# A change to a kernel

A Trainium2 kernel in raw Bass for eight cores. Each change is traced through the code before it is run; then its result is given, and at the end why.

## The inputs

From the reference program:

~~~python
D_MODEL = 1024
BATCH = 1
SEQ = 256
DEPTH = 2
CHUNK = 64
N_MIXERS = 2
EPS = 1e-6
NEG_INF = -1e30
SG_BLOCK = 128
SG_GROUPS = 8
SG_HALF = 3 * D_MODEL
SG_GROUP_DIM = SG_HALF // SG_GROUPS
ATT_HEADS = 16
ATT_KV_HEADS = 4
ATT_HEAD_DIM = 64
ATT_GROUP = ATT_HEADS // ATT_KV_HEADS
WINDOW = 128
W_CHUNKS = WINDOW // CHUNK
BAND = W_CHUNKS * CHUNK
REL_BUCKETS = 32
REL_MAX_DIST = 128
PEER_HEADS = 8
PEER_NKEYS = 128
PEER_EXPERTS = PEER_NKEYS * PEER_NKEYS
PEER_TOPK = 16
PEER_DK = 256
PEER_DK_HALF = PEER_DK // 2
PEER_TOKEN_BLOCK = 128
N_A_LAYERS = (DEPTH + 1) // 2
N_B_LAYERS = DEPTH // 2
kernel_name = "hybrid_gmlp_swa_sink_peer"
_drawn_inputs = setup_inputs
def setup_inputs(seed: int = 0) -> dict:
    key = jax.random.key(seed)
    ks = iter(jax.random.split(key, 32))
    def nrm(shape, scale):
        return jax.random.normal(next(ks), shape, jnp.float32) * scale
    D = D_MODEL
    qkv_w = (ATT_HEADS + 2 * ATT_KV_HEADS) * ATT_HEAD_DIM
    return {
        "x": nrm((BATCH, SEQ, D), 1.0),
        "rel_bias": nrm((REL_BUCKETS, ATT_HEADS), 0.5),
        "norm_mix_g": 1.0 + nrm((DEPTH, D), 0.02),
        "norm_ffn_g": 1.0 + nrm((DEPTH, D), 0.02),
        "norm_out_g": 1.0 + nrm((D,), 0.02),
        "sg_w_in": nrm((N_A_LAYERS, D, 2 * SG_HALF), D ** -0.5),
        "sg_b_in": nrm((N_A_LAYERS, 2 * SG_HALF), 0.02),
        "sg_ln_g": 1.0 + nrm((N_A_LAYERS, SG_HALF), 0.02),
        "sg_ln_b": nrm((N_A_LAYERS, SG_HALF), 0.02),
        "sg_w_s": nrm((N_A_LAYERS, SG_GROUPS, SG_BLOCK, SG_BLOCK), SG_BLOCK ** -0.5),
        "sg_b_s": 1.0 + nrm((N_A_LAYERS, SG_GROUPS, SG_BLOCK), 0.02),
        "sg_w_out": nrm((N_A_LAYERS, SG_HALF, D), SG_HALF ** -0.5),
        "sg_b_out": nrm((N_A_LAYERS, D), 0.02),
        "att_w_qkv": nrm((N_B_LAYERS, D, qkv_w), D ** -0.5),
        "att_b_qkv": nrm((N_B_LAYERS, qkv_w), 0.02),
        "att_sinks": nrm((N_B_LAYERS, ATT_HEADS), 0.5),
        "att_w_o": nrm((N_B_LAYERS, ATT_HEADS * ATT_HEAD_DIM, D), (ATT_HEADS * ATT_HEAD_DIM) ** -0.5),
        "att_b_o": nrm((N_B_LAYERS, D), 0.02),
        "peer_w_query": nrm((DEPTH, D, PEER_HEADS * PEER_DK), D ** -0.5),
        "peer_b_query": nrm((DEPTH, PEER_HEADS * PEER_DK), 0.02),
        "peer_sub_keys": nrm((DEPTH, PEER_HEADS, 2, PEER_NKEYS, PEER_DK_HALF), PEER_DK_HALF ** -0.5),
        "peer_u": nrm((DEPTH, PEER_EXPERTS, D), D ** -0.5),
        "peer_v": nrm((DEPTH, PEER_EXPERTS, D), PEER_TOPK ** -0.5),
    }
def setup_inputs(seed=0):
    import zlib
    import numpy as np
    out = dict(_drawn_inputs(seed))
    spreads = {}
    factors = {'norm_ffn_g': 7.975,
     'norm_out_g': 23.535,
     'sg_ln_g': 9.944,
     'sg_ln_b': 10.501,
     'sg_b_s': 8.764,
     'att_b_qkv': 17.845,
     'att_sinks': 23.055,
     'att_b_o': 15.491,
     'peer_b_query': 8.075,
     'sg_b_out': 4.469,
     'rel_bias': 4.946}
    for name, (base, spread) in spreads.items():
        noise = np.random.default_rng([zlib.crc32(name.encode()), seed]).standard_normal(out[name].shape)
        drawn = base * np.exp(spread * noise) if base else spread * noise
        out[name] = __import__('jax').numpy.asarray(drawn.astype(out[name].dtype))
    for name, factor in factors.items():
        out[name] = (out[name] * factor).astype(out[name].dtype)
    return out
~~~

## The kernel

This version passes the check below. Parts that the changes do not touch are left out, as marked.

~~~python
from contextlib import ExitStack
import concourse.bass as bass
from concourse import mybir
F32 = mybir.dt.float32
F32R = mybir.dt.float32r
U32 = mybir.dt.uint32
ACT = mybir.ActivationFunctionType
ALU = mybir.AluOpType
AX = mybir.AxisListType
CORES = 8
P = 128
D = 1024
T = 256
CHUNK = 64
OWN = CHUNK
COPIES = P // OWN
DC = D // P
HALF = 512
HALVES = D // HALF
HALF_BLOCKS = HALF // P
SG = 3072
# ... lines 22 to 31 left out
HEAD_DIM = 64
KV_HEADS = 4
BUCKETS = 32
PEER_HEADS = 8
KEYS = 128
EXPERTS = KEYS * KEYS
TOPK = 16
# ... lines 39 to 41 left out
DONE = 16
PER_GROUP = 4
AT_V = 0
AT_U = AT_V + PER_GROUP * V_GROUPS
AT_OUT = AT_U + PER_GROUP * V_GROUPS
AT_Q = [AT_OUT + SG // P, 0]
PER_HEAD = 2
HEAD_COLS = 2 * P
AT_AQ = AT_Q[0] + PER_HEAD * PEER_HEADS
AT_KV = AT_AQ + DC
AT_WO = AT_KV + PER_GROUP
# ... lines 53 to 59 stand in the diff
EXT_AFTER = 3
# ... lines 61 to 63 left out
DIAGS = 4
GB = 3
SCORED = 4
# ... lines 67 to 69 left out
QUARTER = D // COPIES
SLOTS = [PEER_HEADS * TOPK, PEER_HEADS * TOPK // COPIES]
# ... lines 72 to 74 left out
AQ_COLS = D // COPIES
PAIRS = AQ_COLS // P
LOGITS = COPIES * PAIRS
OWN_CHUNKS = DC // 2
# ... lines 79 to 83 left out
QUERY_AT = {2: 1, 3: 6, 4: 11, 5: 16, 6: 21, 7: 33}
# ... lines 85 to 93 stand in the diff
    def __init__(self, eng, sem):
        self.eng, self.sem, self.n = eng, sem, 0
    def add(self, ins):
        ins.then_inc(self.sem, 1)
        self.n += 1
    def wait(self, but=0):
        self.eng.wait_ge(self.sem, self.n - but)
    def link(self, ins):
        self.add(ins)
        self.wait()
def build(nc, a, out):
    with ExitStack() as ctx:
        def sem(name):
            return ctx.enter_context(nc.semaphore(name))
# ... lines 108 to 115 left out
        def take(name, shape, dtype=F32):
            t = at(name, shape, dtype, cursor[0])
            cursor[0] += size(shape)
            return t
# ... lines 120 to 130 left out
        KB = 1024
        raw = take("raw", [P, RAW, D])
        x = take("x_sb", [P, D])
        h = take("h_sb", [P, D])
        gain = take("gain", [P, D])
        ident = take("ident", [P, P])
        token_sum = take("token_sum", [P, P])
# ... lines 138 to 140 left out
        q_bias = take("q_bias", [P, 2, 2 * PEER_HEADS])
        iota = take("iota", [P, TOPK])
        ones = take("ones", [P, 1])
        eps = take("eps", [P, 1])
        diag = take("diag", [P, DIAGS, P])
        bias_hl = take("bias_hl", [2 * BIAS_ROWS, HALF], F32R)
        expert = take("expert", [P, PEER_HEADS * TOPK], U32)
        expert_uv = take("expert_uv", [P, SPLIT, 2], U32)
        gate = take("gate", [P, PEER_HEADS * TOPK])
        gate_sum = take("gate_sum", [P, PEER_HEADS])
        dot = take("dot", [P, SLOTS[0]])
        act_v = take("act_v", [P, SLOTS[0]])
        ssq = take("ssq", [P, 6, HALVES])
        ssum = take("ssum", [P, 6])
        std = take("std", [P, 6])
        rstd = take("rstd", [P, 6])
        rstd_own = take("rstd_own", [P, 1])
# ... lines 158 to 166 left out
        bs = take("bs", [P, SG_GROUPS])
# ... lines 168 to 174 stand in the diff
        hT, kv_bias, out_bias_q, gain_q = within(
            h0, h0 + 11 * KB, ("hT", [P, DC, P], F32), ("kv_bias", [P, HALF], F32), ("out_bias_q", [P, QUARTER], F32),
# ... lines 177 to 179 left out
        keys, = within(w0, w0 + 8 * KB, ("keys", [P, 2 * PEER_HEADS, KEYS], F32))
# ... lines 181 to 185 left out
        work, cand, rest, spare, top_v, top_i, cand_v, cand_i, cand_ij, idx_ab, copies, aq_bias = within(
# ... lines 187 to 193 left out
        scores, q_sb, qT, mask = within(g0, g0 + 9 * KB, ("scores", [P, SCORED, 2, KEYS], F32), ("q_sb", [P, 2, HEAD_COLS], F32),
# ... lines 195 to 206 left out
        kv_sb, kT, aq_sb, aqT, probs, probsT = within(
            e0, e0 + 16 * KB, ("kv_sb", [P, HALF], F32), ("kT", [P, 2, P], F32), ("aq_sb", [P, AQ_COLS], F32),
            ("aqT", [P, PAIRS, P], F32), ("probs", [P, LOGITS, P], F32), ("probsT", [P, LOGITS, P], F32))
        attT, xq, xg = within(e1 - 8 * KB, e1, ("attT", [P, DC, OWN], F32), ("xq", [P, QUARTER], F32),
                              ("xg", [P, QUARTER], F32))
        top, neg_top, total, sink_e = (take(n, [P, LOGITS]) for n in ("top", "neg_top", "total", "sink_e"))
# ... lines 213 to 229 stand in the diff
        (ident_in, token_sum_in, gain_in, bias_rows_in, const_in, ws_rows_in, ws_in, keys_in,
         att_bias_in, att_rows_in, y_out) = (
            sem(n) for n in (
# ... lines 233 to 267 left out
        def _(sp):
            sp.dma_start(x[:], a["x_win"]).then_inc(x_in[0], DONE)
# ... lines 270 to 276 stand in the diff
                            bias_rows_in, DONE)
                    sp.dma_start(token_sum[:], a["token_sum"]).then_inc(token_sum_in, DONE)
                held = n - RAW
                if AT_U <= held < SPLITS:
# ... lines 281 to 292 stand in the diff
        @block.gpsimd
        def _(pool):
# ... lines 295 to 306 left out
            def gather(layer, s):
# ... lines 308 to 314 left out
                if s >= UV:
                    pool.wait_ge(slot_done, n - UV + 1)
                elif layer == 1 and n % UV == UV - 1:
                    pool.wait_ge(own_mm, HALVES)
                pool.indirect_dma_start(uv[:, n % UV, :], None, a[f"experts{layer}"], bass.IndirectOffsetOnAxis(
                    expert[:, s:s + 1], 0), bounds_check=EXPERTS - 1, oob_is_err=False).then_inc(uv_in[n % UV], DONE)
            pool.memset(ones[:], 1.0).then_inc(consts_set, 1)
            pool.memset(eps[:], EPS).then_inc(consts_set, 1)
# ... lines 323 to 329 stand in the diff
            pool.dma_start(ws_rows[:], a["ws_rows"]).then_inc(ws_rows_in, DONE)
            pool.dma_start(gain[:], a["ffn0"].partition_broadcast(P)).then_inc(gain_in, DONE)
# ... lines 332 to 337 left out
            pool.dma_start(keys[:], a["keys"][0]).then_inc(keys_in, DONE)
            pool.wait_ge(x_added, HALVES)
            for to, name in ((copies, "copies"), (aq_bias, "aq_bias"), (out_bias_q, "out_bias_q"), (kv_bias, "kv_bias"),
                             (gain_q, "gain_q")):
                pool.dma_start(to[:], a[name]).then_inc(att_rows_in, DONE)
            for to, name in ((att_bias, "rel_bias"), (mask, "mask")):
                pool.dma_start(to[:], a[name]).then_inc(att_bias_in, DONE)
# ... lines 345 to 352 stand in the diff
        @block.scalar
        def _(act):
            def split_hi(n):
                if n >= SPLITS:
                    return
                act.wait_ge(raw_in[n % RAW], DONE * (n // RAW + 1))
# ... lines 359 to 361 left out
            def norm_stats(k, n_added):
                for half in range(HALVES):
                    act.wait_ge(x_added, n_added + half + 1)
                    nc.scalar.activation(h[:, half_cut(half)], x[:, half_cut(half)], ACT.Square,
                                         accum_out=ssq[:, k, half:half + 1]).then_inc(ssq_done, 1)
            def norm_root(k, n_sum):
                act.wait_ge(ssum_done, n_sum)
                nc.scalar.activation(std[:, k:k + 1], ssum[:, k:k + 1], ACT.Sqrt, scale=1.0 / D,
                                     bias=eps[:]).then_inc(std_done, 1)
# ... lines 371 to 387 left out
            def query_scored(u):
                act.wait_ge(score_mm, u + 1)
                if u >= SCORED:
                    act.wait_ge(unit_done, u - SCORED + 1)
                nc.scalar.activation(scores[:, u % SCORED, :, :].rearrange("p m n -> p (m n)"),
                                     ps[:, u % 2, 0:2 * KEYS], ACT.Copy).then_inc(score_done, 1)
# ... lines 394 to 457 left out
            for i in range(PER_GROUP * V_GROUPS):
# ... lines 459 to 470 left out
                if i == 11:
                    act.wait_ge(v_rstd_done, 1)
                    nc.scalar.activation(v_ext[:], v_ext[:], ACT.Identity, scale=v_rstd[:, 1:2],
                                         bias=ext_shift[:]).then_inc(v_hat_done, 1)
# ... lines 475 to 483 left out
            norm_root(N_FFN0, 2)
# ... lines 485 to 491 stand in the diff
            gate_exp(0, 0)
# ... lines 493 to 498 left out
            nc.scalar.activation(aqT[:].rearrange("p i t -> p (i t)"), ps[:, 7, 0:AQ_COLS], ACT.Copy).then_inc(
# ... lines 500 to 511 stand in the diff
                nc.scalar.activation(probsT[:, e * PAIRS:(e + 1) * PAIRS, :].rearrange("p j t -> p (j t)"),
                                     ps[:, (4, 6)[e], :], ACT.Copy).then_inc(probsT_done, 1)
            act.wait_ge(pv_mm, 1)
            nc.scalar.activation(attT[:, 0:4, :].rearrange("p m t -> p (m t)"), ps[:, 5, 0:4 * OWN],
                                 ACT.Copy).then_inc(attT_done, 1)
# ... lines 517 to 523 stand in the diff
                act.wait_ge(pe_done, AT_Q[1] + OWN_CHUNKS * (u + 1))
                if u >= 2:
                    act.wait_ge(qT_mm, PEER_HEADS + u - 1)
                nc.scalar.activation(q_sb[:, u % 2, :], ps[:, (5, 0)[u % 2], 0:HEAD_COLS], ACT.Copy).then_inc(q_done, 1)
            def own_query_scored(u):
                act.wait_ge(score_mm, PEER_HEADS + u + 1)
                nc.scalar.activation(scores[:, u, :, :].rearrange("p m n -> p (m n)"), ps[:, 2, u % 2 * 2 * KEYS:(u % 2 + 1) * 2 * KEYS],
                                     ACT.Copy).then_inc(score_done, 1)
            def own_h(half):
                act.wait_ge(own_mm, half + 1)
# ... lines 534 to 540 stand in the diff
            own_query_out(1)
            own_query_scored(1)
            gate_exp(1, 0)
            experts(1)
            nc.scalar.preload_act_table(ACT.Sqrt)
            act.wait_ge(slot_done, sum(SLOTS))
# ... lines 547 to 553 stand in the diff
            seq = Count(dve, dve_seq)
            def split_lo(n):
# ... lines 556 to 558 left out
                nc.vector.tensor_tensor(w_lo[:, n % RING, :], raw[:, n % RAW, :], w_hi[:, n % RING, :].bitcast(F32),
                                        ALU.subtract).then_inc(lo_done, 1)
# ... lines 561 to 609 left out
            def find_indices(k0, k1, among=TOPK):
                seq.wait()
                shape = [P, 2, k1 - k0, among]
                to = work[:, :, k0:k1, 0:among]
                seq.link(nc.vector.tensor_tensor(
                    to, cand_ij[:, :, k0:k1].unsqueeze(3).broadcast_to(shape),
                    iota[:, 0:among].unsqueeze(1).unsqueeze(1).broadcast_to(shape), ALU.is_equal))
                seq.add(nc.vector.tensor_tensor(to, to, top_i[:, :, 0:among].unsqueeze(2).broadcast_to(shape), ALU.mult))
# ... lines 618 to 632 stand in the diff
                        seq.wait(but=1)
                        seq.add(nc.vector.max_index(top_i[:, p, 0:8], top_v[:, p, 0:8], s_of[p]))
                    if known:
# ... lines 636 to 642 stand in the diff
                            grid.rearrange("p (i j) -> p i j", j=8), top_v[:, 0, 0:8].unsqueeze(2).broadcast_to([P, 8, 8]),
# ... lines 644 to 677 left out
                else:
                    seq.link(find_experts(u, 8 if known else 0, TOPK))
                    nc.vector.scalar_tensor_tensor(
                        expert_uv[:], expert[:, SLOTS[layer] - SPLIT:SLOTS[layer]].unsqueeze(2).broadcast_to([P, SPLIT, 2]),
                        2.0, iota[:, 0:2].unsqueeze(1).broadcast_to([P, SPLIT, 2]), ALU.mult, ALU.add).then_inc(unit_done, 1)
            def unit_gate(layer, u):
# ... lines 684 to 699 stand in the diff
                    if s >= SLOTS[layer] - SPLIT:
                        dve.wait_ge(last_u_in[s - SLOTS[layer] + SPLIT], DONE * (layer + 1))
                    else:
                        dve.wait_ge(uv_in[r], DONE * lap)
                    if s0 + s:
# ... lines 705 to 712 stand in the diff
                            if s == at_slot + OWN_TURNED:
# ... lines 714 to 719 left out
                    if layer == 0 and s == BIAS_MASK_AT:
# ... lines 721 to 727 stand in the diff
            dve.wait_ge(ssq_done, HALVES)
            nc.vector.tensor_tensor(ssum[:, N_WIN:N_WIN + 1], ssq[:, N_WIN, 0:1], ssq[:, N_WIN, 1:2],
# ... lines 730 to 753 left out
            for c in range(DC):
                at_col = c % HALF_BLOCKS * P + c // HALF_BLOCKS * EXT
                ins = nc.vector.scalar_tensor_tensor(hT_ext[:, c, :], ps[:, 2, at_col:at_col + EXT], gain_cols[:, 0, c:c + 1],
# ... lines 757 to 841 left out
            for half in range(HALVES):
                nc.vector.scalar_tensor_tensor(h[:, half_cut(half)], x[:, half_cut(half)], rstd[:, N_FFN0:N_FFN0 + 1],
                                               gain[:, half_cut(half)], ALU.mult, ALU.mult).then_inc(h_done, 1)
# ... lines 845 to 848 left out
            evict_hT(N_MIX1, 6)
            norm_rstd(N_MIX1, 3)
# ... lines 851 to 883 stand in the diff
                gain_cols[:, N_FFN1 - N_FFN0 + 1, :].rearrange("p (j c) -> p c j", c=PAIRS).unsqueeze(3).broadcast_to(
                    [P, PAIRS, COPIES, OWN]), ALU.mult).then_inc(hT_done, 1)
            dve.wait_ge(gain_in, 2 * DONE)
            nc.vector.tensor_tensor(xg[:], xq[:], gain[:, 0:QUARTER], ALU.mult).then_inc(xg_done, 1)
            norm_rstd(N_FFN1, 0)
            rstd_on_diagonal(N_FFN1)
            def own_query_turned(u):
                dve.wait_ge(qT_mm, PEER_HEADS + u + 1)
                if u >= 2:
# ... lines 893 to 899 stand in the diff
            for part in range(UNIT_PARTS):
                unit_part(1, 0, part)
# ... lines 902 to 908 left out
        def _(pe):
            def three(to, l_hi, l_lo, r_hi, r_lo, start, stop):
                nc.tensor.matmul(to, l_hi, r_hi, start=start, stop=False)
                nc.tensor.matmul(to, l_hi, r_lo, start=False, stop=False)
                return nc.tensor.matmul(to, l_lo, r_hi, start=False, stop=stop)
            def add_bias(to, row, start=False):
# ... lines 915 to 921 stand in the diff
                    c = 2 * q + i
# ... lines 923 to 948 left out
            def quarters(n, bank, l, start, stop):
                chunk_in(n)
                for j in range(COPIES):
                    mm = nc.tensor.matmul(ps[j * OWN:(j + 1) * OWN, bank, 0:QUARTER], l,
                                          raw[:, n % RAW, j * QUARTER:(j + 1) * QUARTER], start=start, stop=stop,
                                          skip_group_check=True)
                mm.then_inc(pe_done, 1)
# ... lines 956 to 965 left out
            def turn(bank, of):
                for m in range(of.shape[1] // P):
                    mm = nc.tensor.matmul(ps[:, bank, m * P:(m + 1) * P], of[:, m * P:(m + 1) * P], rstd_diag[:],
                                          start=True, stop=True, skip_group_check=True)
                mm.then_inc(qT_mm, 1)
            def query_turn(u):
# ... lines 972 to 976 left out
                turn(4 + u % 2, q_sb[:, u % 2, 0:HEAD_COLS])
            def query_score(u):
# ... lines 979 to 986 stand in the diff
                mm.then_inc(score_mm, 1)
            def query1():
                def products(u):
                    if u >= 2:
                        pe.wait_ge(q_done, PEER_HEADS + u - 1)
                    for c in range(DC):
# ... lines 993 to 995 left out
                        for j in range(COPIES):
                            at_col = c % 2 * HALF + j * HEAD_COLS
                            mm = nc.tensor.matmul(ps[j * OWN:(j + 1) * OWN, (5, 0)[u % 2], 0:HEAD_COLS],
                                                  own_hT[:, c % PAIRS, c // PAIRS, :],
                                                  raw[:, n % RAW, at_col:at_col + HEAD_COLS], start=c == 0, stop=c == DC - 1,
                                                  skip_group_check=True)
                        if c % 2:
                            mm.then_inc(pe_done, 1)
# ... lines 1004 to 1020 stand in the diff
                            at_col = (u % 2 * 2 + m) * KEYS
                            mm = nc.tensor.matmul(ps[rows, 2, at_col:at_col + KEYS], qT[:, u % 2, m, rows],
                                                  keys[:, 2 * (UNITS[1] * g + u) + m, :], start=True, stop=True,
                                                  skip_group_check=True)
                    mm.then_inc(score_mm, 1)
                def whole(half):
                    pe.wait_ge(xg_done, 1)
# ... lines 1028 to 1038 stand in the diff
                turn_own(1)
                score_own(1)
                return products, turn_own, score_own
            def experts(layer):
                s0 = SLOT0[layer]
                for s in range(SLOTS[layer]):
# ... lines 1045 to 1055 left out
                    else:
                        for j in range(COPIES):
                            mm = nc.tensor.matmul(ps[j * OWN:(j + 1) * OWN, OWN_ACC, 0:QUARTER], diag[:, at_diag, 0:OWN],
# ... lines 1059 to 1064 stand in the diff
                            if 0 <= after < DC // A_SLOT:
                                for c in range(A_SLOT * after, A_SLOT * (after + 1)):
# ... lines 1067 to 1206 left out
            for c in range(4, DC):
                query_product(1, c)
# ... lines 1209 to 1225 stand in the diff
                at_col = c % 2 * HALF + piece * (HALF // 2)
                return nc.tensor.matmul(ps[:, bank, 0:HALF // 2], hT[:, c, :], raw[:, n % RAW, at_col:at_col + HALF // 2],
# ... lines 1228 to 1237 left out
            for c in range(DC):
# ... lines 1239 to 1246 left out
                if c == 3:
                    pe.wait_ge(aqT_done, 1)
                    pe.wait_ge(kT_done, 1)
                    for e in range(2):
                        half_rows = slice(HEAD_DIM * e, HEAD_DIM * (e + 1))
# ... lines 1252 to 1266 stand in the diff
                pe.wait_ge(probsT_done, e + 1)
                by_parity = probsT[:, e * PAIRS:(e + 1) * PAIRS, :].rearrange(
                    "p (g i) (b t) -> p b i g t", i=2, t=OWN)[:, :, i]
                for b in range(2):
                    mm = nc.tensor.matmul(
                        ps[HEAD_DIM * b:HEAD_DIM * (b + 1), (5, 7)[kv // 2], 2 * (kv % 2) * OWN:2 * (kv % 2 + 1) * OWN],
                        kv_sb[:, 2 * P + kv * HEAD_DIM:2 * P + (kv + 1) * HEAD_DIM], by_parity[:, b, :, :],
                        start=True, stop=True, skip_group_check=True)
# ... lines 1275 to 1281 stand in the diff
            mm.then_inc(tr_done, 1)
            pe.wait_ge(hT_done, HT_AFTER[N_FFN1])
# ... lines 1284 to 1290 stand in the diff
    import numpy as np
# ... lines 1292 to 1295 left out
def window(core):
    import numpy as np
    c, twin = divmod(core, 2)
# ... lines 1299 to 1304 left out
def kernel(**inputs):
# ... lines 1306 to 1319 left out
    stream = np.concatenate([
# ... lines 1321 to 1324 left out
        axis=0)
# ... lines 1326 to 1332 stand in the diff
        "gain_q": np.repeat(w["norm_out_g"].reshape(COPIES, QUARTER), OWN, axis=0),
# ... lines 1334 to 1342 left out
        "iota": np.tile(np.arange(TOPK, dtype=np.float32), (P, 1)),
# ... lines 1344 to 1356 left out
    for core in range(CORES):
        c, own, before, twin = window(core)
# ... lines 1359 to 1374 left out
        mine = {
# ... lines 1376 to 1379 left out
            "ws_rows": np.concatenate([ws, ws_ext.reshape(SG_GROUPS, EXT, P)], axis=1).transpose(2, 0, 1),
# ... lines 1381 to 1387 stand in the diff
    nc = bacc.Bacc("TRN2", target_bir_lowering=False, num_devices=1)
# ... lines 1389 to 1394 left out
~~~

## The check

Each version is built for the chip and then run in the instruction-level simulator with its race detector on. The run must end, and the outputs must be finite and agree with the reference within bounds. A version can fail by a data race, a semaphore race, a deadlock, NaN or inf, wrong values, a read of memory that it has not written, or a refusal by the build. The simulator fills memory that was never written with NaN and refuses most reads of bytes that still belong to an earlier tile.

## Change 1, to the kernel above

~~~diff
--- before.py
+++ after.py
@@ -53,7 +53,8 @@
 AT_Q[1] = AT_WO + DC
 CHUNKS = AT_Q[1] + PER_HEAD * PEER_HEADS
 SPLITS = AT_Q[0]
-HELD_BACK = AT_AQ + DC // 2
+HELD_BACK = AT_AQ
+HELD_PAIRS = (CHUNKS - HELD_BACK) // 2
 RAW = 18
 RING = 5
 AHEAD = 4
@@ -85,9 +86,10 @@
 A_SLOT = 2
 Q_OUT, Q_TURN, Q_TURNED, Q_SCORE, Q_SCORED = 4, 5, 6, 7, 8
 BIAS_MASK_AT = 8
+BIAS_MM_AT = 56
 OWN_QUERY_AT = {2: 1, 3: 7}
 OWN_OUT, OWN_TURN, OWN_TURNED, OWN_SCORE, OWN_SCORED = 1, 2, 3, 4, 5
-CONSTS = 4
+CONSTS = 5
 ATT_ROWS = 5
 N_WIN, N_EXT, N_FFN0, N_MIX1, N_FFN1, N_OUT = range(6)
 class Count:
@@ -168,7 +170,9 @@
         row_sum = take("row_sum", [P, SG_GROUPS])
         att_bias = take("att_bias", [P, LOGITS, P])
         sink = take("sink", [P, LOGITS])
-        idle = take("idle", [P, 1])
+        role = take("role", [P, 2])
+        held_at = take("held_at", [P, HELD_PAIRS])
+        held_row = take("held_row", [P, HELD_PAIRS], U32)
         h0 = region(11 * KB)
         hT_hi, hT_lo, hT_ext = within(h0, h0 + 11 * KB, ("hT_hi", [P, DC, P], F32R), ("hT_lo", [P, DC, P], F32R),
                                       ("hT_ext", [P, DC, EXT], F32))
@@ -213,17 +217,21 @@
         assert cursor[0] <= nc.sbuf_usable_end, (cursor[0], nc.sbuf_usable_end)
         ps = ctx.enter_context(nc.psum_tensor("ps", [P, 8, HALF], F32))
         ACC = 6
-        OWN_ACC = 3
+        OWN_ACC = 1
+        SUMS = 3
         def half_cut(half):
             return slice(half * HALF, (half + 1) * HALF)
         own_hT = hT[:, 0:PAIRS, :].rearrange("p c (j t) -> p c j t", t=OWN)
         yq = h[:, half_cut(1)]
+        idle, active = role[:, 0:1], role[:, 1:2]
         raw_in = [sem(f"raw_in{s}") for s in range(RAW)]
         uv_in = [sem(f"uv_in{s}") for s in range(UV)]
         gb_in = [sem(f"gb_in{s}") for s in range(GB)]
         last_u_in = [sem(f"last_u_in{s}") for s in range(SPLIT)]
         keys1_in = sem("keys1_in")
         tail_set = sem("tail_set")
+        held_row_done = sem("held_row_done")
+        held_in = [sem(f"held_in{s}") for s in range(RAW // 2)]
         x_in = [sem("x_in_win"), sem("x_in_ext")]
         gain_cols_in, xT_done, ext_ssq_done, ext_diag_done, ext_sum_mm, bcast_mm = (
             sem(n) for n in ("gain_cols_in", "xT_done", "ext_ssq_done", "ext_diag_done", "ext_sum_mm", "bcast_mm"))
@@ -270,7 +278,7 @@
             sp.dma_start(ident[:], a["ident"]).then_inc(ident_in, DONE)
             sp.dma_start(gain_cols[:], a["gain_cols"]).then_inc(gain_cols_in, DONE)
             sp.dma_start(x_ext[:], a["x_ext"]).then_inc(x_in[1], DONE)
-            for n in range(CHUNKS):
+            for n in range(HELD_BACK):
                 if n == AHEAD:
                     for copy in range(2):
                         sp.dma_start(bias_rows[copy * BIAS_ROWS:(copy + 1) * BIAS_ROWS, :], a["bias_rows"]).then_inc(
@@ -281,12 +289,10 @@
                     sp.wait_ge(lo_done, held + 1)
                 elif held >= 0:
                     sp.wait_ge(pe_done, held + 1)
-                if n == HELD_BACK:
-                    sp.wait_ge(slot_done, SLOTS[0] - 4)
-                if n == AT_Q[1] + OWN_CHUNKS:
-                    sp.wait_ge(score_mm, PEER_HEADS)
-                    sp.dma_start(keys[:], a["keys"][1]).then_inc(keys1_in, DONE)
                 sp.dma_start(raw[:, n % RAW, :], a["stream"][n]).then_inc(raw_in[n % RAW], DONE)
+            sp.wait_ge(score_mm, PEER_HEADS)
+            sp.wait_ge(pe_done, AT_WO)
+            sp.dma_start(keys[:], a["keys"][1]).then_inc(keys1_in, DONE)
             sp.wait_ge(y_done, 1)
             sp.dma_start(out, yq).then_inc(y_out, DONE)
             sp.wait_ge(y_out, DONE)
@@ -323,7 +329,7 @@
             pool.memset(tail[:], 0.0).then_inc(tail_set, 1)
             pool.wait_ge(tail_set, 1)
             pool.wait_ge(hi_done, LOADS_AFTER)
-            for to, name in ((iota, "iota"), (idle, "idle"), (sink, "sink"), (q_bias, "q_bias")):
+            for to, name in ((iota, "iota"), (role, "role"), (held_at, "held_at"), (sink, "sink"), (q_bias, "q_bias")):
                 pool.dma_start(to[:], a[name]).then_inc(const_in, DONE)
             for to, name in ((ws, "ws"), (ws_ext, "ws_ext"), (bs, "bs")):
                 pool.dma_start(to[:], a[name]).then_inc(ws_in, DONE)
@@ -345,8 +351,17 @@
             for s in range(SLOTS[0] - SPLIT):
                 gather(0, s)
             gather_halves(0)
-            pool.wait_ge(dot_done, SLOTS[0])
-            pool.dma_start(gain[:, 0:QUARTER], a["ffn1_q"]).then_inc(gain_in, DONE)
+            pool.wait_ge(held_row_done, 1)
+            for k in range(HELD_PAIRS):
+                n = HELD_BACK + 2 * k
+                pool.wait_ge(pe_done, n + 2 - RAW)
+                pool.indirect_dma_start(raw[:, n % RAW:n % RAW + 2, :].rearrange("p a d -> p (a d)"), None, a["held"],
+                                        bass.IndirectOffsetOnAxis(held_row[:, k:k + 1], 0),
+                                        bounds_check=HELD_PAIRS * P - 1, oob_is_err=False).then_inc(
+                    held_in[n % RAW // 2], DONE)
+                if k == RAW // 2 - 1:
+                    pool.wait_ge(dot_done, SLOTS[0])
+                    pool.dma_start(gain[:, 0:QUARTER], a["ffn1_q"]).then_inc(gain_in, DONE)
             for s in range(SLOTS[1] - SPLIT):
                 gather(1, s)
             gather_halves(1)
@@ -485,7 +500,6 @@
             nc.scalar.preload_act_table(ACT.Exp)
             query_out(0)
             query_turned(0)
-            query_scored(0)
             query_out(1)
             query_turned(1)
             query_scored(1)
@@ -500,12 +514,15 @@
                 aqT_done, 1)
             act.wait_ge(kT_mm, 1)
             nc.scalar.activation(kT[:].rearrange("p i k -> p (i k)"), ps[:, 6, 0:2 * P], ACT.Copy).then_inc(kT_done, 1)
-            act.wait_ge(neg_top_done, 1)
-            for j in range(LOGITS):
-                nc.scalar.activation(probs[:, j, :], ps[:, 2 + j // PAIRS, j % PAIRS * P:(j % PAIRS + 1) * P], ACT.Exp,
-                                     bias=neg_top[:, j:j + 1], accum_out=total[:, j:j + 1]).then_inc(prob_exp, 1)
-            act.wait_ge(sink_sum, 1)
-            nc.scalar.activation(sink_e[:], sink_e[:], ACT.Exp).then_inc(prob_exp, 1)
+            for e in range(2):
+                act.wait_ge(neg_top_done, e + 1)
+                for i in range(PAIRS):
+                    j = e * PAIRS + i
+                    nc.scalar.activation(probs[:, j, :], ps[:, 2 + e, i * P:(i + 1) * P], ACT.Exp,
+                                         bias=neg_top[:, j:j + 1], accum_out=total[:, j:j + 1]).then_inc(prob_exp, 1)
+                act.wait_ge(sink_sum, e + 1)
+                some = slice(e * PAIRS, (e + 1) * PAIRS)
+                nc.scalar.activation(sink_e[:, some], sink_e[:, some], ACT.Exp).then_inc(prob_exp, 1)
             nc.scalar.preload_act_table(ACT.Sqrt)
             for e in range(2):
                 act.wait_ge(probsT_mm, e + 1)
@@ -517,7 +534,7 @@
             act.wait_ge(xq_done, 1)
             nc.scalar.activation(aq_sb[:], xq[:], ACT.Square, accum_out=ssq[:, N_FFN1, 0:1]).then_inc(xq_ssq_done, 1)
             act.wait_ge(ssq_mm, 1)
-            nc.scalar.activation(std[:, N_FFN1:N_FFN1 + 1], ps[:, 1, 0:1], ACT.Sqrt, scale=1.0 / D,
+            nc.scalar.activation(std[:, N_FFN1:N_FFN1 + 1], ps[:, SUMS, 0:1], ACT.Sqrt, scale=1.0 / D,
                                  bias=eps[:]).then_inc(std_done, 1)
             nc.scalar.preload_act_table(ACT.Exp)
             def own_query_out(u):
@@ -534,7 +551,6 @@
                 nc.scalar.activation(h[:, half_cut(half)], ps[:, ACC + half, :], ACT.Copy,
                                      scale=rstd[:, N_FFN1:N_FFN1 + 1]).then_inc(h_done, 1)
             own_query_out(0)
-            own_query_scored(0)
             act.wait_ge(rstd_done, N_FFN1 + 1)
             for half in range(HALVES):
                 own_h(half)
@@ -547,7 +563,7 @@
             nc.scalar.activation(h[:, half_cut(0)], ps[:, OWN_ACC, 0:QUARTER], ACT.Square,
                                  accum_out=ssq[:, N_OUT, 0:1]).then_inc(out_ssq_done, 1)
             act.wait_ge(ssq_mm, 2)
-            nc.scalar.activation(std[:, N_OUT:N_OUT + 1], ps[:, 1, 0:1], ACT.Sqrt, scale=1.0 / D,
+            nc.scalar.activation(std[:, N_OUT:N_OUT + 1], ps[:, SUMS, 0:1], ACT.Sqrt, scale=1.0 / D,
                                  bias=eps[:]).then_inc(std_done, 1)
         @block.vector
         def _(dve):
@@ -618,15 +634,20 @@
             def find_experts(u, k0, k1, among=TOPK):
                 seq.wait()
                 seq.link(nc.vector.tensor_reduce(idx_ab[:, :, k0:k1], work[:, :, k0:k1, 0:among], AX.X, ALU.add))
-                seq.link(nc.vector.tensor_scalar(idx_ab[:, 1, k0:k1], idx_ab[:, 1, k0:k1], idle[:], None, ALU.add))
+                seq.link(nc.vector.tensor_scalar(idx_ab[:, 1, k0:k1], idx_ab[:, 1, k0:k1], idle, None, ALU.add))
                 return nc.vector.scalar_tensor_tensor(expert[:, u * TOPK + k0:u * TOPK + k1], idx_ab[:, 0, k0:k1],
                                                       float(KEYS), idx_ab[:, 1, k0:k1], ALU.mult, ALU.add)
             def unit_part(layer, u, part):
                 s_of = [scores[:, u % SCORED, p, :] for p in range(2)]
+                if u == 0 and part == 0:
+                    s_of = [ps[:, (0, 2)[layer], p * KEYS:(p + 1) * KEYS] for p in range(2)]
                 known = 1 if u == 0 else 0
                 seq.wait()
                 if part == 0:
-                    dve.wait_ge(score_done, layer * PEER_HEADS + u + 1)
+                    if u == 0:
+                        dve.wait_ge(score_mm, layer * PEER_HEADS + 1)
+                    else:
+                        dve.wait_ge(score_done, layer * (PEER_HEADS - 1) + u)
                     for p in range(2):
                         seq.add(nc.vector.max(top_v[:, p, 0:8], s_of[p]))
                     for p in range(2):
@@ -636,7 +657,7 @@
                         seq.wait()
                         seq.link(nc.vector.scalar_tensor_tensor(idx_ab[:, 0, 0:1], top_i[:, 0, 0:1], float(KEYS),
                                                                 top_i[:, 1, 0:1], ALU.mult, ALU.add))
-                        nc.vector.tensor_scalar(expert[:, 0:1], idx_ab[:, 0, 0:1], idle[:], None,
+                        nc.vector.tensor_scalar(expert[:, 0:1], idx_ab[:, 0, 0:1], idle, None,
                                                 ALU.add).then_inc(first_done, 1)
                         grid = rest[:, 0:64]
                         seq.link(nc.vector.tensor_tensor(
@@ -684,16 +705,10 @@
                 dve.wait_ge(exp_done, UNIT0[layer] + u + 1)
                 seq.link(nc.vector.reciprocal(gate_sum[:, u:u + 1], gate_sum[:, u:u + 1]))
                 part = gate[:, u * TOPK:(u + 1) * TOPK]
-                seq.link(nc.vector.tensor_scalar(part, part, gate_sum[:, u:u + 1], None, ALU.mult))
+                seq.link(nc.vector.tensor_scalar(part, part, gate_sum[:, u:u + 1], active, ALU.mult, ALU.mult))
             def experts(layer):
                 s0 = SLOT0[layer]
                 cols, spread = ((P, ident[:]), (OWN, token_sum[:, 0:OWN]))[layer]
-                def place(s):
-                    dve.wait_ge(gelu_done, s0 + s + 1)
-                    if s0 + s >= DIAGS:
-                        dve.wait_ge(slot_done, s0 + s - DIAGS + 1)
-                    nc.vector.tensor_scalar(diag[:, (s0 + s) % DIAGS, 0:cols], spread, act_v[:, s:s + 1],
-                                            gate[:, s:s + 1], ALU.mult, ALU.mult).then_inc(diag_done, 1)
                 unit_gate(layer, 0)
                 for s in range(SLOTS[layer]):
                     r, lap = slot_place(layer, s)
@@ -705,8 +720,6 @@
                         dve.wait_ge(dot_done, s0 + s)
                     nc.vector.tensor_tensor_reduce(gain[:], uv[:, r, 0:D], h[:], 1.0, 0.0, ALU.mult, ALU.add,
                                                    dot[:, s:s + 1]).then_inc(dot_done, 1)
-                    if s:
-                        place(s - 1)
                     u, i = divmod(s, TOPK)
                     if layer == 1:
                         for v, at_slot in OWN_QUERY_AT.items():
@@ -721,7 +734,12 @@
                         dve.wait_ge(att_bias_in, 2 * DONE)
                         nc.vector.tensor_tensor(att_bias[:], att_bias[:], mask[:].unsqueeze(1).broadcast_to(
                             [P, LOGITS, P]), ALU.add).then_inc(mask_added, 1)
-                place(SLOTS[layer] - 1)
+                        nc.vector.tensor_copy(held_row[:], held_at[:]).then_inc(held_row_done, 1)
+                    dve.wait_ge(gelu_done, s0 + s + 1)
+                    if s0 + s >= DIAGS:
+                        dve.wait_ge(slot_done, s0 + s - DIAGS + 1)
+                    nc.vector.tensor_scalar(diag[:, (s0 + s) % DIAGS, 0:cols], spread, act_v[:, s:s + 1],
+                                            gate[:, s:s + 1], ALU.mult, ALU.mult).then_inc(diag_done, 1)
             dve.wait_ge(x_in[0], DONE)
             nc.vector.tensor_tensor_reduce(h[:, half_cut(1)], x[:, half_cut(1)], x[:, half_cut(1)], 1.0, 0.0, ALU.mult,
                                            ALU.add, ssq[:, N_WIN, 1:2]).then_inc(ssq_done, 1)
@@ -851,33 +869,36 @@
             dve.wait_ge(att_rows_in, ATT_ROWS * DONE)
             seq.add(nc.vector.tensor_scalar(aq_bias[:], aq_bias[:], HEAD_DIM ** -0.5, None, ALU.mult))
             dve.wait_ge(rstd_mm, 1)
-            seq.link(nc.vector.tensor_scalar(rstd_own[:], ps[:, 1, 0:1], HEAD_DIM ** -0.5, None, ALU.mult))
+            seq.link(nc.vector.tensor_scalar(rstd_own[:], ps[:, 6, 2 * P:2 * P + 1], HEAD_DIM ** -0.5, None, ALU.mult))
             nc.vector.scalar_tensor_tensor(aq_sb[:], ps[:, 5, 0:QUARTER], rstd_own[:], aq_bias[:], ALU.mult,
                                            ALU.add).then_inc(aq_done, 1)
             k_cut, v_cut = slice(0, HALF // 2), slice(HALF // 2, HALF)
             dve.wait_ge(k_mm, 1)
             nc.vector.scalar_tensor_tensor(kv_sb[:, k_cut], ps[:, 4, 0:HALF // 2], rstd[:, N_MIX1:N_MIX1 + 1],
                                            kv_bias[:, k_cut], ALU.mult, ALU.add).then_inc(k_done, 1)
-            dve.wait_ge(logit_mm, 1)
-            seq.link(nc.vector.tensor_reduce(top[:].rearrange("p (e i) -> p e i", e=2),
-                                             ps[:, 2:4, :].rearrange("p e (i k) -> p e i k", k=P), AX.X, ALU.max))
-            seq.link(nc.vector.tensor_tensor(top[:], top[:], sink[:], ALU.max))
-            nc.vector.tensor_scalar(neg_top[:], top[:], -1.0, None, ALU.mult).then_inc(neg_top_done, 1)
-            nc.vector.tensor_tensor(sink_e[:], sink[:], top[:], ALU.subtract).then_inc(sink_sum, 1)
+            halves_of = [slice(e * PAIRS, (e + 1) * PAIRS) for e in range(2)]
+            for e, some in enumerate(halves_of):
+                dve.wait_ge(logit_mm, e + 1)
+                seq.link(nc.vector.tensor_reduce(top[:, some], ps[:, 2 + e, :].rearrange("p (i k) -> p i k", k=P), AX.X,
+                                                 ALU.max))
+                seq.link(nc.vector.tensor_tensor(top[:, some], top[:, some], sink[:, some], ALU.max))
+                nc.vector.tensor_scalar(neg_top[:, some], top[:, some], -1.0, None, ALU.mult).then_inc(neg_top_done, 1)
+                nc.vector.tensor_tensor(sink_e[:, some], sink[:, some], top[:, some], ALU.subtract).then_inc(sink_sum, 1)
             dve.wait_ge(pe_done, AT_WO)
             nc.vector.scalar_tensor_tensor(kv_sb[:, v_cut], ps[:, 0, 0:HALF // 2], rstd[:, N_MIX1:N_MIX1 + 1],
                                            kv_bias[:, v_cut], ALU.mult, ALU.add).then_inc(v_done, 1)
-            dve.wait_ge(prob_exp, LOGITS + 1)
-            seq.link(nc.vector.tensor_tensor(total[:], total[:], sink_e[:], ALU.add))
-            seq.link(nc.vector.reciprocal(total[:], total[:]))
-            for j in range(LOGITS):
-                nc.vector.tensor_scalar(probs[:, j, :], probs[:, j, :], total[:, j:j + 1], None, ALU.mult).then_inc(
-                    probs_done, 1)
+            for e, some in enumerate(halves_of):
+                dve.wait_ge(prob_exp, (PAIRS + 1) * (e + 1))
+                seq.link(nc.vector.tensor_tensor(total[:, some], total[:, some], sink_e[:, some], ALU.add))
+                seq.link(nc.vector.reciprocal(total[:, some], total[:, some]))
+                for j in range(e * PAIRS, (e + 1) * PAIRS):
+                    nc.vector.tensor_scalar(probs[:, j, :], probs[:, j, :], total[:, j:j + 1], None, ALU.mult).then_inc(
+                        probs_done, 1)
             dve.wait_ge(pv_mm, 1)
             nc.vector.tensor_copy(attT[:, 4:8, :].rearrange("p m t -> p (m t)"), ps[:, 7, 0:4 * OWN]).then_inc(
                 attT_done, 1)
             dve.wait_ge(pe_done, AT_Q[1])
-            nc.vector.tensor_tensor(xq[:], ps[:, 3, 0:QUARTER], out_bias_q[:], ALU.add).then_inc(xq_done, 1)
+            nc.vector.tensor_tensor(xq[:], ps[:, OWN_ACC, 0:QUARTER], out_bias_q[:], ALU.add).then_inc(xq_done, 1)
             dve.wait_ge(tr_done, 8)
             nc.vector.tensor_tensor(
                 own_hT, ps[:, 0, 0:PAIRS * P].rearrange("p (c j t) -> p c j t", c=PAIRS, t=OWN),
@@ -893,7 +914,7 @@
                     dve.wait_ge(score_mm, PEER_HEADS + u - 1)
                 nc.vector.tensor_tensor(
                     qT[:, u % 2, :, :].rearrange("p m (g t) -> p m g t", t=OWN),
-                    ps[:, (4, 1)[u % 2], 0:2 * P].rearrange("p (m g t) -> p m g t", m=2, t=OWN),
+                    ps[:, (4, 3)[u % 2], 0:2 * P].rearrange("p (m g t) -> p m g t", m=2, t=OWN),
                     q_bias[:, 1, :].rearrange("p (g u m) -> p u m g", u=UNITS[1], m=2)[:, u].unsqueeze(3).broadcast_to(
                         [P, 2, COPIES, OWN]), ALU.add).then_inc(qT_done, 1)
             own_query_turned(0)
@@ -915,7 +936,10 @@
                 select = own_sum_r[0:2 * BIAS_ROWS, row:row + 1].broadcast_to([2 * BIAS_ROWS, P])
                 return nc.tensor.matmul(to, select, bias_hl[:], start=start, stop=not start)
             def chunk_in(n):
-                pe.wait_ge(raw_in[n % RAW], DONE * (n // RAW + 1))
+                if n >= HELD_BACK:
+                    pe.wait_ge(held_in[n % RAW // 2], DONE * ((n - HELD_BACK) // RAW + 1))
+                else:
+                    pe.wait_ge(raw_in[n % RAW], DONE * (n // RAW + 1))
             def win_products(n, q, bank):
                 pe.wait_ge(lo_done, n + 1)
                 for i in range(2):
@@ -979,8 +1003,8 @@
                 pe.wait_ge(qT_done, 2 * (u + 1))
                 if u == 0:
                     pe.wait_ge(keys_in, DONE)
-                if u >= 2:
-                    pe.wait_ge(score_done, u - 1)
+                if u >= 3:
+                    pe.wait_ge(score_done, u - 2)
                 for m in range(2):
                     mm = nc.tensor.matmul(ps[:, u % 2, m * KEYS:(m + 1) * KEYS], qT[:, u % 2, m, :],
                                           keys[:, 2 * u + m, :], start=True, stop=True, skip_group_check=True)
@@ -1004,17 +1028,17 @@
                         if u == 0 and c == 1:
                             pe.wait_ge(token_sum_in, DONE)
                             pe.wait_ge(xq_ssq_done, 1)
-                            nc.tensor.matmul(ps[:, 1, 0:1], token_sum[:], ssq[:, N_FFN1, 0:1], start=True, stop=True,
+                            nc.tensor.matmul(ps[:, SUMS, 0:1], token_sum[:], ssq[:, N_FFN1, 0:1], start=True, stop=True,
                                              skip_group_check=True).then_inc(ssq_mm, 1)
                 def turn_own(u):
                     pe.wait_ge(q_done, PEER_HEADS + u + 1)
                     if u >= 2:
                         pe.wait_ge(qT_done, 2 * PEER_HEADS + u - 1)
-                    turn((4, 1)[u % 2], q_sb[:, u % 2, :])
+                    turn((4, 3)[u % 2], q_sb[:, u % 2, :])
                 def score_own(u):
                     pe.wait_ge(qT_done, 2 * PEER_HEADS + u + 1)
-                    if u >= 2:
-                        pe.wait_ge(score_done, PEER_HEADS + u - 1)
+                    if u >= 3:
+                        pe.wait_ge(score_done, PEER_HEADS + u - 3)
                     for m in range(2):
                         for g in range(COPIES):
                             rows = slice(g * OWN, (g + 1) * OWN)
@@ -1028,11 +1052,11 @@
                     nc.tensor.matmul(ps[:, ACC + half, :], copies[:, half, :], xg[:], start=True,
                                      stop=True).then_inc(own_mm, 1)
                 products(0)
-                nc.tensor.matmul(ps[:, OWN_ACC, 0:QUARTER], ident[:], xq[:], start=True, stop=False, skip_group_check=True)
                 pe.wait_ge(diag_rstd_done, 3)
                 turn_own(0)
                 pe.wait_ge(keys1_in, DONE)
                 score_own(0)
+                nc.tensor.matmul(ps[:, OWN_ACC, 0:QUARTER], ident[:], xq[:], start=True, stop=False, skip_group_check=True)
                 whole(0)
                 whole(1)
                 products(1)
@@ -1059,6 +1083,11 @@
                                                   uv[:, r, D + j * QUARTER:D + (j + 1) * QUARTER], start=False, stop=last,
                                                   skip_group_check=True)
                     mm.then_inc(slot_done, 1)
+                    if layer == 0 and s == BIAS_MM_AT:
+                        pe.wait_ge(mask_added, 1)
+                        for e in range(2):
+                            nc.tensor.matmul(ps[:, 2 + e, :], ident[:], att_bias[:, e * PAIRS:(e + 1) * PAIRS, :], start=True,
+                                             stop=False, skip_group_check=True)
                     if layer == 0:
                         for u, at_slot in QUERY_AT.items():
                             after = s - at_slot
@@ -1209,17 +1238,13 @@
             query_turn(1)
             query_score(1)
             experts(0)
-            pe.wait_ge(mask_added, 1)
-            for e in range(2):
-                nc.tensor.matmul(ps[:, 2 + e, :], ident[:], att_bias[:, e * PAIRS:(e + 1) * PAIRS, :], start=True, stop=False,
-                                 skip_group_check=True)
             transposes(x, x_added, HALVES)
             pe.wait_ge(hT_done, HT_AFTER[N_MIX1])
             for c in range(DC):
                 quarters(AT_AQ + c, 5, hT[:, c, 0:OWN], c == 0, c == DC - 1)
             pe.wait_ge(rstd_done, N_MIX1 + 1)
             pe.wait_ge(att_rows_in, ATT_ROWS * DONE)
-            nc.tensor.matmul(ps[:, 1, 0:1], copies[:, 0, :], rstd[:, N_MIX1:N_MIX1 + 1], start=True,
+            nc.tensor.matmul(ps[:, 6, 2 * P:2 * P + 1], copies[:, 0, :], rstd[:, N_MIX1:N_MIX1 + 1], start=True,
                              stop=True).then_inc(rstd_mm, 1)
             def key_value(c, piece, bank):
                 n = AT_KV + c // 2
@@ -1252,15 +1277,15 @@
                         for i in range(PAIRS):
                             mm = nc.tensor.matmul(ps[:, 2 + e, i * P:(i + 1) * P], aqT[half_rows, i, :],
                                                   kT[half_rows, i % 2, :], start=False, stop=True, skip_group_check=True)
-                    mm.then_inc(logit_mm, 1)
+                        mm.then_inc(logit_mm, 1)
+            for j in range(COPIES):
+                nc.tensor.matmul(ps[j * OWN:(j + 1) * OWN, OWN_ACC, 0:QUARTER], ident[:, 0:OWN],
+                                 x[:, j * QUARTER:(j + 1) * QUARTER], start=True, stop=False, skip_group_check=True)
             for j in range(LOGITS):
                 pe.wait_ge(probs_done, j + 1)
                 mm = nc.tensor.transpose(ps[:, (4, 6)[j // PAIRS], j % PAIRS * P:(j % PAIRS + 1) * P], probs[:, j, :], ident[:])
                 if j % PAIRS == PAIRS - 1:
                     mm.then_inc(probsT_mm, 1)
-            for j in range(COPIES):
-                nc.tensor.matmul(ps[j * OWN:(j + 1) * OWN, 3, 0:QUARTER], ident[:, 0:OWN],
-                                 x[:, j * QUARTER:(j + 1) * QUARTER], start=True, stop=False, skip_group_check=True)
             pe.wait_ge(v_done, 1)
             for kv in (0, 2, 1, 3):
                 e, i = kv % 2, kv // 2
@@ -1275,7 +1300,7 @@
             mm.then_inc(pv_mm, 1)
             pe.wait_ge(attT_done, 2)
             for m in range(DC):
-                quarters(AT_WO + m, 3, attT[:, m, :], False, m == DC - 1)
+                quarters(AT_WO + m, OWN_ACC, attT[:, m, :], False, m == DC - 1)
             pe.wait_ge(xq_done, 1)
             for i in range(PAIRS):
                 mm = nc.tensor.transpose(ps[:, 0, i * P:(i + 1) * P], xq[:, i * P:(i + 1) * P], ident[:])
@@ -1284,7 +1309,7 @@
             own_products, own_turn, own_score = query1()
             experts(1)
             pe.wait_ge(out_ssq_done, 1)
-            nc.tensor.matmul(ps[:, 1, 0:1], token_sum[:], ssq[:, N_OUT, 0:1], start=True, stop=True,
+            nc.tensor.matmul(ps[:, SUMS, 0:1], token_sum[:], ssq[:, N_OUT, 0:1], start=True, stop=True,
                              skip_group_check=True).then_inc(ssq_mm, 1)
 def buckets(rel):
     import math
@@ -1326,7 +1351,8 @@
     bias_rows = np.concatenate([b_in[v_order], b_in[:SG], w["sg_b_out"][0]]).reshape(-1, HALF)
     bias_rows = np.concatenate([bias_rows, np.zeros((BIAS_ROWS - len(bias_rows), HALF), np.float32)])
     everyone = {
-        "stream": stream,
+        "stream": stream[:HELD_BACK],
+        "held": stream[HELD_BACK:].reshape(HELD_PAIRS, 2, P, D).transpose(0, 2, 1, 3).reshape(HELD_PAIRS * P, 2 * D),
         "bias_rows": bias_rows,
         "kv_bias": np.tile(b_qkv[None, D:], (P, 1)),
         "aq_bias": np.repeat(b_qkv[:D][q_order].reshape(COPIES, QUARTER), OWN, axis=0),
@@ -1381,7 +1407,9 @@
             "bs": np.concatenate([b_s[:, own_at, :][:, own], b_s[:, before_at, :]], axis=1).T,
             "rel_bias": w["rel_bias"][rel_buckets(core)].reshape(OWN, P, 2, 2, 2, 2).transpose(5, 0, 3, 4, 2, 1).reshape(
                 P, LOGITS, P),
-            "idle": np.full((P, 1), twin * EXPERTS, np.float32),
+            "role": np.tile(np.array([[twin * EXPERTS, 1 - twin]], np.float32), (P, 1)),
+            "held_at": (np.arange(HELD_PAIRS)[None, :] * P + np.arange(P)[:, None]
+                        + twin * HELD_PAIRS * P).astype(np.float32),
             "mask": mask,
         }
         maps.append(everyone | {k: np.ascontiguousarray(v) for k, v in mine.items()})
~~~

### Trace

1. The diff in order.
   - Constants: HELD_BACK becomes AT_AQ. HELD_PAIRS, BIAS_MM_AT = 56 and CONSTS = 5 are set.
   - Buffers: `idle` becomes `role`; `held_at` and `held_row` are new. OWN_ACC moves to bank 1, SUMS is bank 3, and `held_in` has 9 semaphores.
   - SP streams only to HELD_BACK, then loads keys[1].
   - Pool loads role and held_at, and fetches the held chunks in pairs by indirect DMA.
   - ACT drops both unit-0 score copies and splits the softmax by e.
   - DVE reads unit-0 scores from PSUM, multiplies gates by `active`, places diag in the same slot, copies held_row and splits the softmax.
   - PE changes: chunk_in, score waits, bank numbers, the bias matmul at slot 56, rstd_mm in bank 6, two logit_mm increments and an earlier x matmul.
   - Host: stream and held arrays, role, held_at.

2. Numbers. With V_GROUPS = 6 (SG / HALF), AT_U = 24, AT_OUT = 48, AT_Q[0] = 72, AT_AQ = 88, AT_KV = 96, AT_WO = 100, AT_Q[1] = 108, CHUNKS = 124. HELD_PAIRS = 18. Pair k = 0 has n = 88, slots 16 and 17, held_in[8]. k = 1 has n = 90, slots 0 and 1. k = 9 has n = 106, held_in[8] again. k = 17 has n = 122, slots 14 and 15. No pair crosses the ring's end.

3. Can a pair land on raw bytes still in use? k = 0 waits pe_done >= 72, so chunks 70 and 71 are finished. k = 8 waits 88, k = 9 waits 90, k = 17 waits 106. Each count covers both previous occupants. chunk_in(88) and chunk_in(105) want 16; chunk_in(106) and chunk_in(123) want 32. The second increment of held_in[8] is issued only after PE consumed 88 and 89, which required the first. No wait is ambiguous.

4. Can Pool block? Layer-0 gathers finish with experts(0). Pairs 0 to 8 need at most pe_done 88, all layer-0 queries. Then `pool.wait_ge(dot_done, SLOTS[0])` is met by DVE alone. k = 9 to 17 follow PE through 90 to 106, and chunk 105 was fetched by k = 8, so PE reaches 106. Layer-1 gathers begin after that, before PE needs them. SP waits for score_mm 8 and pe_done 100; both precede query1's keys wait.

5. Is the held data right? The host transposes (18, 2, P, D) to (18, P, 2, D), so row k*128+p holds row p of both chunks, matching `"p a d -> p (a d)"`. The copy to U32 occurs at slot 8 of layer 0 and is signalled by held_row_done. Indices up to 4607 are exact in fp32. The twin's indices start at 2304, beyond the bound 2303, with `oob_is_err=False`; its raw retains old finite weights in every slot. Its gates are multiplied by 0. The Pool const loop issues five loads, equal to CONSTS.

6. Unit-0 scores in PSUM. Layer 0 reads bank 0 after score_mm >= 1. Who rewrites bank 0? query_score(2), at slot 8, with its former score_done wait gone. PE has by then waited for diag_done of earlier slots, which DVE increments after unit_gate(0,0), after unit 0's sequenced reads. It closes. query_score(3) waits score_done 1, which is unit 1 now that unit 0 makes no copy. DVE's `layer * (PEER_HEADS - 1) + u` gives 1 for layer 0 u = 1 and 8 for layer 1 u = 1; seven copies occur in layer 0, so both agree.

7. Layer 1 shares bank 2 among units. While DVE reads columns 0 to 255, can score_own(1) write columns 256 to 511 and collide? score_own(1) waits qT_done 18, which is own_query_turned(1) on DVE. The printed order is own_query_turned(0) then the unit-0 parts; turned(1) is later, in left-out lines. score_own(2) needs q_done for unit 2, given by ACT behind the unit-1 copy. score_own(3) waits score_done 8, the unit-1 copy. These order the accesses named; the unit-2 copy comes before score_own(3) by q_done for unit 3, given by ACT behind that copy.

8. Does a later part of unit 0 read `scores[:, 0]`, which nobody fills for unit 0 now? The substitution holds only for `part == 0`. The printed max and max_index are in part 0; the rest of the function (644 to 677) is left out, so this remains open. Nothing printed shows such a read.

9. Bank 1 as OWN_ACC. The x matmuls start it after the logits; unit 7's ACT copy was ordered through its gate and diag. quarters add with start False, DVE reads it for xq, and PE waits xq_done. Then the ident matmul starts it anew after score_own(0). Turns moved to 4 and 3, sums to 3, products use 5 and 0, scores 2. Nothing clears bank 1's bits during experts(1).

10. Bank 3. The sum is written at c == 1 of products(0), after the softmax reads. ACT reads it into std before own_query_out, so q_done for unit 1 orders turn_own(1) behind it. The last sum follows turned(3), which score_own(3) awaited.

11. Bias matmul at slot 56 fills banks 2 and 3. The last query begins at 33 and is scored by 41, its q_done awaited by the turn. The transposes of x formerly ran with the bias already in those banks, so they do not disturb it. Logits then add with start False on bits that are set.

12. rstd_mm writes bank 6 column 256 after x_added. kT transposes into 0:256 follow k_done, which DVE gives after reading rstd. No collision there.

13. Softmax split. logit_mm is 1 then 2; DVE on bank 2 while PE writes bank 3 uses different banks. prob_exp is 5 after e = 0 and 10 after e = 1, as DVE waits. ACT reading bank 2 beside DVE on bank 3 is also disjoint. probs_done reaches 8.

14. Diag in the same slot: DVE at s waits for gelu s, whose dot was just made. PE's turn at slot at+5 needs diag at+5, now placed in that slot, before turned at at+6. For layer 1, turn at at+2 and turned at at+3 likewise. ACT's expert loop is left out, but query_out at at+4 needs PE slot at+3 only. No cycle appears. The two [P,1] fp32 scalars in unit_gate share a dtype, as the Trainium skill's VectorE page requires.

15. Nothing printed fails. The riskiest access is DVE reading unit 0 from bank 2 against score_own(1), closed by qT_done; the residue is the unseen later parts of unit 0. The forecast is a pass.

Verdict before the run: it passes the check (chance of passing: 77 in 100).

### Result

The version passed the check. It also gave the right result on a Trainium2 chip.

## Why change 1 passed

A near version failed with a data race:

~~~text
PsumBankConflict: PSUM bank conflict (core 0): Activation READ(ps) and the earlier DVE READ(ps) both use PSUM bank 0, partitions 0-31, and nothing orders them: the earlier instruction is DVE instruction #168 and engine Activation is only synchronized with DVE instructions through #164.
Prior Instruction I-2417 : DVE Max out=[dt.float32@top_v_109_set+16:[[32, 128], [1, 8]]] in=[dt.float32@ps_set+128:[[4096, 128], [1, 128]]]  update:S[dve_seq]++1
Current Instruction I-1518 : ACT Activation wait:S[score_mm]>=1 out=[dt.float32@scores_118_set:[[1024, 128], [1, 256]]] in=[dt.float32@ps_set:[[4096, 128], [1, 256]], 0, 1, 0] func=ActivationFunctionType.Copy  update:S[score_done]++1
~~~

From that version to this one:

~~~diff
--- before.py
+++ after.py
@@ -501,5 +501,4 @@
             query_out(0)
             query_turned(0)
-            query_scored(0)
             query_out(1)
             query_turned(1)
@@ -553,5 +552,4 @@
                                      scale=rstd[:, N_FFN1:N_FFN1 + 1]).then_inc(h_done, 1)
             own_query_out(0)
-            own_query_scored(0)
             act.wait_ge(rstd_done, N_FFN1 + 1)
             for half in range(HALVES):
@@ -650,5 +648,5 @@
                         dve.wait_ge(score_mm, layer * PEER_HEADS + 1)
                     else:
-                        dve.wait_ge(score_done, layer * PEER_HEADS + u + 1)
+                        dve.wait_ge(score_done, layer * (PEER_HEADS - 1) + u)
                     for p in range(2):
                         seq.add(nc.vector.max(top_v[:, p, 0:8], s_of[p]))
@@ -1006,6 +1004,6 @@
                 if u == 0:
                     pe.wait_ge(keys_in, DONE)
-                if u >= 2:
-                    pe.wait_ge(score_done, u - 1)
+                if u >= 3:
+                    pe.wait_ge(score_done, u - 2)
                 for m in range(2):
                     mm = nc.tensor.matmul(ps[:, u % 2, m * KEYS:(m + 1) * KEYS], qT[:, u % 2, m, :],
@@ -1040,6 +1038,6 @@
                 def score_own(u):
                     pe.wait_ge(qT_done, 2 * PEER_HEADS + u + 1)
-                    if u >= 2:
-                        pe.wait_ge(score_done, PEER_HEADS + u - 1)
+                    if u >= 3:
+                        pe.wait_ge(score_done, PEER_HEADS + u - 3)
                     for m in range(2):
                         for g in range(COPIES):
~~~

The riskiest move is letting DVE take unit 0's scores straight from PSUM: `s_of = [ps[:, (0, 2)[layer], p * KEYS:(p + 1) * KEYS] for p in range(2)]`. The near version kept ACT's `query_scored(0)`. After `score_mm>=1`, ACT copied columns 0 to 255 of bank 0 while DVE's Max read columns 128 to 255. DVE waits on the same `score_mm`, so both readers were released together. The message names this pair, I-1518 and I-2417: two reads with nothing ordering them.

The deciding rule comes from the message. The Trainium skill's PSUM page agrees: two engines on one bank and quadrant collide, reads included.

In this version the copy is gone, so DVE is the only reader of unit 0's scores. `own_query_scored(0)` is gone too; it had the same shape in bank 2, though no printed message names that pair.

The counts follow the removed copies. Layer 0 now makes seven, so `layer * (PEER_HEADS - 1) + u` gives 1 and 8 for unit 1. `score_done, u - 2` gives 1 for unit 3, and `PEER_HEADS + u - 3` gives 8.

For rewrites, `score_own(2)` waits for `qT_done` 19, which DVE gives after its unit-0 reads if the left-out order is as expected. `query_score(2)` likely follows those reads through the slot chain.

The trace in hindsight. The forecast was right, but by an incomplete route. Step 6 recounted the semaphores correctly (1, 8 and seven copies). Yet no step asked whether ACT and DVE could read unit 0's bank together, the pair the near run names. Step 1 noted that both copies were dropped, and step 6 used this only for the counts. Step 15 ranked `score_own(1)` as the main risk.

One clause is false. Step 4 says that `dot_done, SLOTS[0]` is met by DVE alone, but DVE now waits in each slot for ACT's `gelu_done` and from the fifth slot also for PE's `slot_done`, so the count needs all three engines.

Step 7's ordering of `own_query_turned(1)`, step 12's `k_done` wait and step 14's ACT loop rested on left-out lines. V_GROUPS = 6 in step 2 was inferred. Step 8's doubt is settled for layer 0: with that copy gone, a later read of the unfilled unit-0 scores would have met NaN or been refused as bytes of an earlier tile.

To carry over. When a DVE read moves from an SBUF copy to the PSUM bank itself, check that the old ACT copy of that bank is removed or ordered against it, since two reads also collide, and then recount every wait on the copy's semaphore.
